# A change to a kernel

A Trainium2 kernel in raw Bass. Each change is traced through the code before it is run; then its result is given, and at the end why.

## The inputs

From the reference program:

~~~python
D_MODEL = 2048
BATCH = 1
SEQ = 256
DEPTH = 1
MIX_WIDTH = D_MODEL
RWKV_WIDTH = MIX_WIDTH // 2
CONV_WIDTH = MIX_WIDTH - RWKV_WIDTH
HEAD_DIM = 64
RWKV_HEADS = RWKV_WIDTH // HEAD_DIM
CONV_GROUPS = CONV_WIDTH // HEAD_DIM
CONV_K = 3
DECAY_LORA = max(32, int(round(1.8 * RWKV_WIDTH ** 0.5 / 32)) * 32)
AAA_LORA = max(32, int(round(1.8 * RWKV_WIDTH ** 0.5 / 32)) * 32)
GATE_LORA = max(32, int(round(0.6 * RWKV_WIDTH ** 0.8 / 32)) * 32)
RWKV_COLS = 3 * RWKV_WIDTH + DECAY_LORA + AAA_LORA + GATE_LORA
CONV_COLS = 3 * CONV_WIDTH
IN_COLS = RWKV_COLS + CONV_COLS
NORM_EPS = 1e-6
GN_EPS = 64e-5
PEER_HEADS = 8
N_KEYS = 128
N_EXPERTS = N_KEYS * N_KEYS
PEER_QUERY_DIM = 256
PEER_HALF = PEER_QUERY_DIM // 2
PEER_TOPK = 16
PEER_TOKEN_BLOCK = 128
kernel_name = 'hybrid_rwkv7_shortconv_peer_layer'
_drawn_inputs = setup_inputs
def setup_inputs(seed: int = 0) -> dict:
    key = jax.random.key(seed)
    ks = jax.random.split(key, 32)
    L, D = DEPTH, D_MODEL
    nrm = lambda k, shape, std: jax.random.normal(k, shape, jnp.float32) * std
    return {
        'x': nrm(ks[0], (BATCH, SEQ, D), 1.0),
        'c': nrm(ks[1], (BATCH, D), 1.0),
        'ada_w': nrm(ks[2], (L, D, 6 * D), 0.5 * D ** -0.5),
        'ada_b': nrm(ks[3], (L, 6 * D), 0.01),
        'pre_mix_w': 1.0 + nrm(ks[4], (L, D), 0.02),
        'post_mix_w': 1.0 + nrm(ks[5], (L, D), 0.02),
        'w_in': nrm(ks[6], (L, D, IN_COLS), D ** -0.5),
        'rwkv_mix': jax.random.uniform(ks[7], (L, RWKV_COLS), jnp.float32),
        'w0': -1.0 + nrm(ks[8], (L, RWKV_WIDTH), 0.5),
        'w_up': nrm(ks[9], (L, DECAY_LORA, RWKV_WIDTH), 0.1),
        'a0': nrm(ks[10], (L, RWKV_WIDTH), 0.1),
        'a_up': nrm(ks[11], (L, AAA_LORA, RWKV_WIDTH), 0.5 * AAA_LORA ** -0.5),
        'g_up': nrm(ks[12], (L, GATE_LORA, RWKV_WIDTH), GATE_LORA ** -0.5),
        'k_k': 0.85 + nrm(ks[13], (L, RWKV_WIDTH), 0.05),
        'k_a': 1.0 + nrm(ks[14], (L, RWKV_WIDTH), 0.05),
        'r_k': nrm(ks[15], (L, RWKV_HEADS, HEAD_DIM), 0.1),
        'ln_x_w': 1.0 + nrm(ks[16], (L, RWKV_WIDTH), 0.02),
        'ln_x_b': nrm(ks[17], (L, RWKV_WIDTH), 0.01),
        'conv_w': nrm(ks[18], (L, CONV_K, CONV_WIDTH), CONV_K ** -0.5),
        'conv_norm_w': 1.0 + nrm(ks[19], (L, CONV_WIDTH), 0.02),
        'w_out': nrm(ks[20], (L, MIX_WIDTH, D), MIX_WIDTH ** -0.5),
        'pre_ffn_w': 1.0 + nrm(ks[21], (L, D), 0.02),
        'post_ffn_w': 1.0 + nrm(ks[22], (L, D), 0.02),
        'w_q': nrm(ks[23], (L, D, PEER_HEADS * PEER_QUERY_DIM), D ** -0.5),
        'sub_keys_1': nrm(ks[24], (L, PEER_HEADS, N_KEYS, PEER_HALF), PEER_HALF ** -0.5),
        'sub_keys_2': nrm(ks[25], (L, PEER_HEADS, N_KEYS, PEER_HALF), PEER_HALF ** -0.5),
        'expert_u': nrm(ks[26], (L, N_EXPERTS, D), D ** -0.5),
        'expert_v': nrm(ks[27], (L, N_EXPERTS, D), (PEER_HEADS * PEER_TOPK) ** -0.5),
    }
def setup_inputs(seed=0):
    import zlib
    import numpy as np
    out = dict(_drawn_inputs(seed))
    spreads = {}
    factors = {'k_k': 2.943, 'ln_x_w': 3.373, 'ln_x_b': 5.758, 'post_ffn_w': 8.0}
    for name, (base, spread) in spreads.items():
        noise = np.random.default_rng([zlib.crc32(name.encode()), seed]).standard_normal(out[name].shape)
        drawn = base * np.exp(spread * noise) if base else spread * noise
        out[name] = __import__('jax').numpy.asarray(drawn.astype(out[name].dtype))
    for name, factor in factors.items():
        out[name] = (out[name] * factor).astype(out[name].dtype)
    return out
~~~

## The kernel

This version passes the check below. Parts that the changes do not touch are left out, as marked.

~~~python
from contextlib import ExitStack
import math
import numpy as np
import concourse.bass as bass
from concourse import mybir
ALU = mybir.AluOpType
ACT = mybir.ActivationFunctionType
AX = mybir.AxisListType
F32 = mybir.dt.float32
I32 = mybir.dt.int32
U32 = mybir.dt.uint32
BF16 = mybir.dt.bfloat16
P = 128
D = 2048
T = 256
TB = T // P
KC = D // P
VECS = 6
# ... lines 19 to 25 left out
R, K, V, B, C, X_ = range(6)
WSLOTS = 6
LORA = 3
PAIRS = 8
PC = 16
MIX_R, MIX_K, MIX_V, W0, A0, K_K, K_A, R_K, LN_W, LN_B, CW0, CW1, CW2, CN = range(14)
CH = 64
HALVES = (slice(0, CH), slice(CH, P))
NCH = T // CH
LEVELS = 6
# ... lines 36 to 52 left out
class Steps:
    def __init__(self, sem, names, lead=False):
        self.sem, self.names, self.per = sem, names.split(), len(names.split())
        assert len(set(self.names)) == self.per
        self.lead = self.per if lead else 0
        self.next = 0
    def at(self, name, i=0):
        return i * self.per + (self.lead + self.names.index(name) + 1)
    def done(self, ins, name):
        assert self.names[self.next % self.per] == name, (self.names[self.next % self.per], name)
        self.next += 1
        return ins.then_inc(self.sem, 1)
def build_layer(nc, x, cols, ada, w_in, w_tail, lora_up, keys,
                u_dense, u_rows, v_dense, v_rows, out):
    with ExitStack() as ctx:
        arena_size = 53200
        arena = ctx.enter_context(nc.sbuf_tensor("arena", [P, arena_size], F32))
        ps = ctx.enter_context(nc.psum_tensor("ps", [P, 4096], F32))
# ... lines 71 to 76 left out
        def view(a, *shape):
            n = int(np.prod(shape))
            v = arena[:, a:a + n]
            if len(shape) == 2:
# ... lines 81 to 86 stand in the diff
        def sem(name):
# ... lines 88 to 96 stand in the diff
        h2T = hT
        colp = new(NCOL)
        ident, ones = new(P), new(P)
# ... lines 100 to 106 stand in the diff
        modc = new(VECS, KC)
        s1c, s2c = new(KC), new(KC)
        gcol = new(2, KC)
# ... lines 110 to 130 left out
        pp, npp = [new(PC), new(PC)], new(PC)
        dz = new(3, T)
        dr, dk, dv = (dz[:, n, :] for n in range(3))
        zr, zk, zv = (new(T) for _ in range(3))
        ewa = new(2, T)
        reset = new(T)
        cs, cse, Wt, Wi, We = (new(T) for _ in range(5))
        kkr, kk2, rn, kk, kka, t1, kf, rk = (new(T) for _ in range(8))
        gT = [new(T), new(T)]
# ... lines 140 to 157 stand in the diff
        gw1 = new(D)
        junk_at = take(0)
        junk = new(D)
# ... lines 161 to 221 left out
        v0 = Steps(sem("vec_prologue"), "den rec silu " + " ".join(before_small(0)) + " xn0 xn1 " + " ".join(
            " ".join([n for n in group_sums(g) if n not in before_small(g)] +
                     (before_small(g + 1) if g + 1 < EG else []) + [f"m{g} s{g} n{g}"]) for g in range(EG)) +
            " zero dl0 dl1 dl2 ml0 ml1 ml2 res1 reset sg")
        a0 = Steps(sem("act_prologue"), "expc sq0 sq1 ln exp " + " ".join(f"e{k}" for k in range(0, KC, 2)) + " " +
# ... lines 227 to 245 stand in the diff
        p2 = Steps(sem("pe_output"), "gate1 " + " ".join(f"tr{k}" for k in range(0, KC, 2)) + " rows")
        m_sq = sem("mix_squares_summed")
# ... lines 248 to 265 left out
        turned, turn_out = sem("one_hot_turned"), sem("turned_one_hot_evacuated")
# ... lines 267 to 280 left out
        def early_free(eng, q):
# ... lines 282 to 284 left out
            eng.wait_ge(v0.sem, v0.at(f"d{g}_{pos}_1_1"))
# ... lines 286 to 290 left out
        def _(sp):
# ... lines 292 to 373 left out
        def _(pool):
            nconst = [0]
            def const(ins):
                nconst[0] += 1
# ... lines 378 to 384 stand in the diff
            const(nc.gpsimd.memset(bmean, 0.0))
            after()
# ... lines 387 to 407 left out
            for r in HALVES:
                for v, op, fill, step in ((identc, ALU.not_equal, 1.0, -1), (strict, ALU.is_gt, 0.0, 1), (incl, ALU.is_ge, 0.0, 1)):
                    after()
                    const(nc.gpsimd.affine_select(out=v[r, :], in_=v[r, :], compare_op=op, fill=fill, base=0,
                                                  pattern=[[step, CH]], channel_multiplier=-step))
# ... lines 413 to 422 stand in the diff
                    pool.wait_ge(z_out, j * 6 + (LORA + n + 1))
                    gn.done(tt(d, z[:, n, 0:T], z[:, n, 1:ZS], ALU.subtract), name)
                pool.wait_ge(vn.sem, vn.at("kkr", j))
                gn.done(tt(kk2, kkr, kkr, ALU.mult), "kk2")
# ... lines 427 to 446 stand in the diff
                    if m == 5:
                        pool.wait_ge(vm.sem, vm.at("c2", i))
                        gm.done(tt(cy, cy, z[:, B, 1:ZS], ALU.mult), "cyb")
                        pool.wait_ge(gm.sem, gm.at("cyb", i))
# ... lines 451 to 453 left out
                pool.wait_ge(vm.sem, vm.at("yc", i))
# ... lines 455 to 508 left out
        def _(act):
            act.dma_start(colp, cols).then_inc(cols_in, 16)
# ... lines 511 to 516 left out
            act.wait_ge(consts, NCONST)
# ... lines 518 to 529 left out
            def z_copy(m, dst):
                act.wait_ge(w_used, m + 1)
                nc.scalar.activation(dst, bank(6 + z_bank[0] % 2, 0, T), ACT.Copy).then_inc(z_out, 1)
                z_bank[0] += 1
            def z_copy_first(m, dst):
                act.wait_ge(w_used, m + 1)
                nc.scalar.activation(dst, bank(m, 0, T), ACT.Copy).then_inc(z_out, 1)
# ... lines 537 to 546 left out
            A = nc.scalar.activation
            flat = lambda v: v.rearrange("p a b -> p (a b)")
            def next_a(j, par):
                act.wait_ge(pn.sem, pn.at("wa", j))
                act.wait_ge(vn.sem, vn.at("npp", j))
                an.done(A(ewa[:, 0, :], bank(0, 0, T), ACT.Exp, bias=npp[:, W0:W0 + 1], scale=-1.0), "ew")
# ... lines 553 to 562 stand in the diff
                an.done(A(Wi, cs, ACT.Exp, scale=DECAY), "Wi")
                act.wait_ge(vn.sem, vn.at("cse", j))
                an.done(A(We, cse, ACT.Exp, scale=-DECAY), "We")
                act.wait_ge(pn.sem, pn.at("kks", j))
                an.done(A(rn, bank(1, 0, T), ACT.Ln, bias=cst[:, 2:3]), "lnk")
                act.wait_ge(an.sem, an.at("lnk", j))
                an.done(A(rn, rn, ACT.Exp, scale=-0.5), "rn")
            def act_round(i, par, last):
                tiles = [0]
                def copies(point):
                    while not last and tiles[0] < TILES_AT[point]:
                        t = tiles[0]
                        if t == 3:
                            act.wait_ge(gm.sem, gm.at("cyb", i))
                        z_copy(i * 6 + (LORA + 6 + t), z[:, t, 1:ZS])
# ... lines 578 to 617 stand in the diff
                copies("wa")
                act.wait_ge(pm.sem, pm.at("var", i))
                step("lny", rsy, bank(5, 0, T), ACT.Ln, bias=cst[:, 1:2])
                act.wait_ge(am.sem, am.at("lny", i))
# ... lines 622 to 666 left out
            for g in range(4):
                act.wait_ge(w_used, WOUT + 16 + 4 * (g + 1))
                for h in range(2):
                    nc.scalar.activation(qT[:, 4 * g + 2 * h:4 * g + 2 * h + 2, :], bank3(2 * (g % 2) + h, 2), ACT.Copy).then_inc(q_out, 1)
                if g == 0:
                    act.wait_ge(p2.sem, p2.at("rows"))
# ... lines 673 to 675 left out
                for b in range(TB):
                    act.wait_ge(sc_ps, 2 * g + b + 1)
                    nc.scalar.activation(scores[b][:, 4 * g:4 * g + 4, :], bank3(4 + 2 * (g % 2) + b, 4), ACT.Copy).then_inc(sc_out, 1)
            for j in range(NKEYS):
# ... lines 680 to 684 left out
                nc.scalar.activation(dense[:, :, j // 2, :, j % 2], bank(5 + j % 2, 0, T).rearrange("p (b t) -> p b t", b=TB), ACT.Copy).then_inc(tile_out, 1)
# ... lines 686 to 754 left out
        def _(pe):
            mm = nc.tensor.matmul
# ... lines 757 to 839 left out
            def next_b(j):
                pe.wait_ge(gn.sem, gn.at("kk2", j))
                pe.wait_ge(an.sem, an.at("gT", j))
# ... lines 843 to 860 left out
            def pe_round(i, par, last_round):
                S = pm
                state = [0]
                def fill(point):
                    while last_round and state[0] < OUT_AT[point]:
                        if state[0] == 0:
                            pe.wait_ge(vm.sem, (PAIRS - 1) * vm.per)
                            pe.wait_ge(z_out, LORA + 6 * PAIRS)
                        out_chunk(0, state[0])
                        state[0] += 1
                    while not last_round and state[0] < FILL_AT[point]:
                        t, e = divmod(state[0], 8)
                        slot, b = (LORA + t) % WSLOTS, 6 + (LORA + t) % 2
                        if e == 0:
                            pe.wait_ge(land[slot], i * 16 + 16 * ((LORA + 6 + t) // WSLOTS + 2))
                            pe.wait_ge(z_out, i * 6 + (LORA + 6 + t - 1))
                        last = eighth(slot, b, e)
# ... lines 878 to 991 stand in the diff
                fill("wa")
                pe.wait_ge(gm.sem, gm.at("sqy", i))
                S.done(mm(bank(5, 0, T), bmean, y, start=True, stop=True), "var")
# ... lines 995 to 1030 left out
            def rows(col, banks):
                for k in range(KC):
                    last = mm(bank(banks[k // 4], k % 4 * P, k % 4 * P + P), col[:, k:k + 1].broadcast_to([P, P]), ident, start=True, stop=True)
                return last
            pe.wait_ge(vm.sem, PAIRS * vm.per)
            pe.wait_ge(am.sem, PAIRS * am.per)
# ... lines 1037 to 1075 left out
                    pe.wait_ge(a2.sem, a2.at("rows"))
# ... lines 1077 to 1167 left out
            for j in range(NKEYS):
# ... lines 1169 to 1175 left out
                if j == D // P - 1:
                    rows(gcol[:, 1, :], (2, 3, 4, 7)).then_inc(gw2_ps, 1)
        @block.vector
        def _(dve):
            V = nc.vector
            tt, ts, stt = V.tensor_tensor, V.tensor_scalar, V.scalar_tensor_tensor
            dve.wait_ge(a0.sem, a0.at("expc"))
            v0.done(ts(tmp16, tmp16, 1.0, None, ALU.add), "den")
            dve.wait_ge(v0.sem, v0.at("den"))
# ... lines 1185 to 1194 left out
            def early_sums(g, lo, hi):
                for pos in range(lo, hi):
# ... lines 1197 to 1199 left out
                    for j in range(0 if pos else 1, 2):
                        k = 2 * pos + j
                        for v in range(2):
# ... lines 1203 to 1209 left out
                            else:
                                dve.wait_ge(v0.sem, v0.at(f"d{g}_{pos}_0_{v}" if j else f"d{g}_{pos - 1}_1_{v}"))
# ... lines 1212 to 1229 left out
            for n in range(LORA):
                dve.wait_ge(z_out, n + 1)
                if n == 0:
                    V.memset(zl[:, :, 0:1], 0.0).then_inc(zl_zero, 1)
                    dve.wait_ge(zl_zero, 1)
                v0.done(tt(dl[:, n, :], zl[:, n, 0:T], zl[:, n, 1:ZS], ALU.subtract), f"dl{n}")
            for n in range(LORA):
                dve.wait_ge(v0.sem, v0.at(f"dl{n}"))
                v0.done(stt(ml[:, n, :], dl[:, n, :], colp[:, C_ML + n:C_ML + n + 1], zl[:, n, 1:ZS], ALU.mult, ALU.add), f"ml{n}")
            v0.done(V.memset(reset, 1.0), "res1")
# ... lines 1240 to 1249 stand in the diff
                                      else colp[:, C_PP + j * PC:C_PP + (j + 1) * PC]), "pp")
                dve.wait_ge(vn.sem, vn.at("pp", j))
                vn.done(ts(npp, p_, -1.0, None, ALU.mult), "npp")
# ... lines 1253 to 1255 left out
                for n, (name, src, d, mx, o) in enumerate((("zr", "dr", dr, MIX_R, zr), ("zk", "dk", dk, MIX_K, zk), ("zv", "dv", dv, MIX_V, zv))):
                    dve.wait_ge(gn.sem, gn.at(src, j))
                    vn.done(stt(o, d, p_[:, mx:mx + 1], z[:, n, 1:ZS], ALU.mult, ALU.add), name)
                dve.wait_ge(vn.sem, vn.at("zk", j))
                vn.done(ts(kkr, zk, p_[:, K_K:K_K + 1], None, ALU.mult), "kkr")
            def next_b(j):
                dve.wait_ge(an.sem, an.at("ea", j))
                vn.done(ts(flat(ewa), flat(ewa), 1.0, None, ALU.add), "den")
                dve.wait_ge(vn.sem, vn.at("den", j))
                vn.done(V.reciprocal(flat(ewa), flat(ewa)), "sig")
                dve.wait_ge(vn.sem, vn.at("sig", j))
                vn.done(V.tensor_tensor_scan(cs, reset, ewa[:, 0, :], 0.0, ALU.mult, ALU.add), "cs")
                dve.wait_ge(vn.sem, vn.at("cs", j))
                vn.done(tt(cse, cs, ewa[:, 0, :], ALU.subtract), "cse")
            def next_c(j, par):
                p_ = pp[par]
                dve.wait_ge(an.sem, an.at("rn", j))
                vn.done(tt(kk, kkr, rn, ALU.mult), "kk")
                dve.wait_ge(vn.sem, vn.at("kk", j))
                vn.done(tt(kka, kk, ewa[:, 1, :], ALU.mult), "kka")
# ... lines 1276 to 1287 stand in the diff
                dve.wait_ge(mod_sum, i + h)
                V.tensor_reduce(modt[:, h * KC // 2:(h + 1) * KC // 2], ps[:, 1024:2048].rearrange("p (a b) -> p a b", b=P),
                                AX.X, ALU.add).then_inc(mod_red, 1)
            def vec_round(i, par, last):
# ... lines 1292 to 1295 left out
                def modulation():
                    n = tile[0]
                    k = 8 * par + n
                    dve.wait_ge(land[WSLOTS + n % 2], i * 64 + 16 * (A_BASE + n // 2 + 1))
                    if k:
# ... lines 1301 to 1320 stand in the diff
                    if m in (2, 3):
                        dve.wait_ge(S.sem, here(f"c{m - 2}"))
# ... lines 1323 to 1342 stand in the diff
                    reduce_half(0, i)
                if not last:
                    next_b(i + 1)
                dve.wait_ge(am.sem, am.at("rsy", i))
                S.done(tt(yc, yc, rsy, ALU.mult), "yn")
                dve.wait_ge(S.sem, here("yn"))
                S.done(ts(yc, yc, p_[:, LN_W:LN_W + 1], p_[:, LN_B:LN_B + 1], ALU.mult, ALU.add), "aff")
                dve.wait_ge(S.sem, here("aff"))
                S.done(tt(yc, yc, bon, ALU.add), "addb")
                dve.wait_ge(S.sem, here("addb"))
# ... lines 1353 to 1355 left out
                if par and not last:
                    reduce_half(1, i)
                    dve.wait_ge(mod_red, i + 3)
                    V.tensor_copy(mod_row(i), modt).then_inc(mod_out, 1)
# ... lines 1360 to 1413 left out
            def r(ins):
                nr[0] += 1
                return ins.then_inc(vr, 1)
# ... lines 1417 to 1495 left out
            dve.wait_ge(a2.sem, a2.at("rows"))
# ... lines 1497 to 1527 left out
            def add_row():
# ... lines 1529 to 1535 left out
                else:
                    dve.wait_ge(v_sum, n)
                    stt(total[b], row, w, total[b], ALU.mult, ALU.add).then_inc(v_sum, 1)
# ... lines 1539 to 1545 left out
            def finish(b):
# ... lines 1547 to 1549 left out
                for c in OUT_COLS:
                    stt(xf[:, b, c], ff[b][:, c], rstd[:, 12 + b:13 + b], xf[:, b, c], ALU.mult, ALU.add).then_inc(fin_v, 1)
# ... lines 1552 to 1584 left out
            while nsum[0] < TB * KTOP:
                add_row()
# ... lines 1587 to 1593 stand in the diff
OUT_AT = dict(atr=0, ktr=0, Xt0=0, T1_1=1, X1=2, Xt1=2, T1_2=3, X2=4, Xt2=4, T1_3=5, X3=6, Xt3=6, T1_4=7, X4=8, Xt4=8, T1_5=9, X5=10,
              qp=10, f=11, s2=12, s3=12, y=12, wa=13, end=14)
# ... lines 1596 to 1617 left out
def kernel(x, c, ada_w, ada_b, pre_mix_w, post_mix_w, w_in, rwkv_mix, w0, w_up, a0, a_up, g_up, k_k, k_a, r_k,
# ... lines 1619 to 1627 left out
    ab = f(ada_b)[0].reshape(VECS, D)
# ... lines 1629 to 1634 left out
    pp = np.stack([as_cols(v) for v in per], 2).reshape(P, PAIRS * PC)
    cols = np.concatenate([as_cols(f(pre_mix_w)[0]), as_cols(f(pre_ffn_w)[0]), as_cols(f(post_mix_w)[0]), as_cols(f(post_ffn_w)[0]),
# ... lines 1637 to 1672 left out
~~~

## The check

Each version is built for the chip and then run in the instruction-level simulator with its race detector on. The run must end, and the outputs must be finite and agree with the reference within bounds. A version can fail by a data race, a semaphore race, a deadlock, NaN or inf, wrong values, a read of memory that it has not written, or a refusal by the build. The simulator fills memory that was never written with NaN and refuses most reads of bytes that still belong to an earlier tile.

## Change 1, to the kernel above

~~~diff
--- before.py
+++ after.py
@@ -81,6 +81,8 @@
                 v = v.rearrange("p (a b) -> p a b", a=shape[0])
             if len(shape) == 3:
                 v = v.rearrange("p (a b c) -> p a b c", a=shape[0], b=shape[1])
+            if len(shape) == 4:
+                v = v.rearrange("p (a b c d) -> p a b c d", a=shape[0], b=shape[1], c=shape[2])
             return v
         def new(*shape):
             return view(take(int(np.prod(shape))), *shape)
@@ -88,9 +90,11 @@
             return ctx.enter_context(nc.semaphore(name))
         def bank(b, lo=0, hi=512):
             return ps[:, b * 512 + lo:b * 512 + hi]
-        def by_head(b):
-            v = ps[:, b * 512:(b + 2) * 512].rearrange("p (h c) -> p h c", h=2)[:, :, 0:P]
-            return v.rearrange("p h (a t) -> p h a t", a=2)
+        def two_banks(b, step=CH):
+            v = ps[:, b * 512:(b + 2) * 512].rearrange("p (q c) -> p q c", q=2)[:, :, 0:2 * step]
+            return v.rearrange("p q (a c) -> p q a c", a=2)
+        def bank_order(v):
+            return v.rearrange("p a q t -> p q a t")
         def bank3(b, n):
             return bank(b).rearrange("p (a b) -> p a b", a=n)
         hT = new(KC, T)
@@ -100,7 +104,7 @@
         front_at = take(0)
         lmask = new(LEVELS, CH)
         bones, bmean = new(P), new(P)
-        identc, strict, incl = new(CH), new(CH), new(CH)
+        identc, strict, incl, zeros = new(CH), new(CH), new(CH), new(CH)
         top[0] = max(top[0], front_at + 5 * TB * P)
         cst = new(4)
         silu_c, tmp16 = new(KC), new(KC)
@@ -140,18 +144,18 @@
         Gt, y, yc, bon, rsy = (new(T) for _ in range(5))
         u = new(T + 2)
         cy, csq, crs = new(T), new(T), new(T)
-        abr = new(NCH, P + CH)
-        ab, rt = abr[:, :, 0:P], abr[:, :, P:]
-        bb, kb, vb = (new(NCH, P) for _ in range(3))
-        LT = new(2, 2, CH)
+        abr = new(2, NCH, CH)
+        ab, rt = abr[:, 0, :, :], abr[:, 1, :, :]
+        bb, kb = new(NCH, CH), new(NCH, CH)
+        by_head, by_parity = new(2, 2, CH), new(2, 2, CH)
         LTm = [new(2, 2, CH) for _ in range(2)]
-        X, XT, T1 = new(2, 2, CH), new(NCH, CH), new(NCH, CH)
-        AKT = new(NCH, CH)
-        RBK = new(NCH, 2, CH)
-        vtok, btok, ktok = new(NCH, P), new(NCH, P), new(NCH, P)
-        UA = new(NCH, 2, P)
-        QPb = new(NCH, 2, P)
-        ET, Fw, St = new(2, P), new(3, P), new(2, P)
+        X, XT, T1 = new(2, 2, CH), new(2, 2, CH), new(2, 2, CH)
+        AKT = new(2, 2, CH)
+        RBK = new(2, 2, 2, CH)
+        vtok, btok, ktok = new(2, 2, CH), new(2, 2, CH), new(2, 2, CH)
+        UA = new(2, 2, 2, CH)
+        QPb = new(2, 2, 2, CH)
+        ET, Fw, St = new(2, CH), new(3, CH), new(2, CH)
         top[0] = g_at
         xs = new(TB, D)
         mixrow = new(TB, D)
@@ -227,19 +231,19 @@
                    " ".join(f"h{k}" for k in range(KC)) + " tanh za tg")
         p0 = Steps(sem("pe_prologue"), "w0 " + " ".join(f"tr{k}" for k in range(0, KC, 2)) + " " +
                    " ".join(f"c{g - 1} w{g}" for g in range(1, EG)) + f" c{EG - 1}")
-        vm = Steps(sem("vec_mixing"), "xa XT0 akt rk rbk bon " + " ".join(f"XT{m} c{m - 1}" for m in (1, 2, 3)) +
-                   " XT4 XT5 qp2 et g s2 s3 yc yn aff addb yg cout")
-        am = Steps(sem("act_mixing"), "lt vtok atok btok ktok X0 T1_1 u1 X1 T1_2 X2 T1_3 X3 T1_4 X4 T1_5 qp1 f0 f1 f2 lnc rsc y lny rsy")
-        pm = Steps(sem("pe_mixing"), "lt lts akt vtr atr btr ktr Xt0 u1 bon " + " ".join(f"T1_{m} X{m}" + (f" Xt{m}" if m < LEVELS - 1 else "") for m in range(1, LEVELS)) +
-                   " qp g_ et conv f s2 s3 y mean var")
+        vm = Steps(sem("vec_mixing"), "xa XT0 akt rk rbk bon " + " ".join(f"T1_{m} c{m - 1}" for m in (1, 2, 3)) +
+                   " T1_4 T1_5 qp2 et g s2 s3 y yc yn aff addb yg cout")
+        am = Steps(sem("act_mixing"), "lb la vtok atok btok ktok X0 u1 XT1 X1 XT2 X2 XT3 X3 XT4 X4 XT5 qp1 f0 f1 f2 lnc rsc yb lny rsy")
+        pm = Steps(sem("pe_mixing"), "lts lt akt vtr atr btr ktr Xt0 u1 bon " + " ".join(f"T1_{m} X{m}" + (f" Xt{m}" if m < LEVELS - 1 else "") for m in range(1, LEVELS)) +
+                   " qp g_ et f s2 conv yb s3 y mean var")
         gm = Steps(sem("pool_mixing"), "m1 u m2 m3 m4 m5 cyb csq sqy")
-        vn = Steps(sem("vec_next"), "pp npp zr zk zv kkr den sig cs cse kk kka t1 kf ab0 ab1 bb0 bb1 rk")
-        an = Steps(sem("act_next"), "ew ea gT vb0 vb1 Wt Wi We lnk rn")
+        vn = Steps(sem("vec_next"), "pp npp zr zk zv kkr den sig cs cse kk kka t1 kf ab bb rk")
+        an = Steps(sem("act_next"), "ew ea gT Wt Wi We lnk rn")
         pn = Steps(sem("pe_next"), "wa g kks", lead=True)
-        gn = Steps(sem("pool_next"), "dr dk dv kk2 kb0 kb1 rt")
+        gn = Steps(sem("pool_next"), "dr dk dv kk2 kb rt")
         mod_sum, mod_out = sem("modulation_turned"), sem("modulation_columns")
         mod_red = sem("modulation_half_reduced")
-        zeroed = sem("blocks_zeroed")
+        zeroed = sem("conv_start_zeroed")
         m_out = sem("mix_evacuated")
         a2 = Steps(sem("act_output"), "gw1 " + " ".join(f"lnm{b} expm{b} sx{b}0 sx{b}1 sx{b}2 sx{b}3 ln{b} exp{b}" for b in range(TB)) + " " + ACT_H + " rows")
         v2 = Steps(sem("vec_output"), "s2a s2 ga1 " + " ".join(f"sq{b} sb{b} mx{b}0 mx{b}1 mx{b}2 mx{b}3 {'m5 ga2 ' * b}sy{b} sz{b} xn{b}0 xn{b}1" for b in range(TB)) + " " + VEC_H)
@@ -378,7 +382,7 @@
                 ins.then_inc(consts, 1)
             def after():
                 pool.wait_ge(consts, nconst[0])
-            for t in (ident, lmask[:, :, :], identc, bones):
+            for t in (ident, lmask[:, :, :], identc, zeros, bones):
                 const(nc.gpsimd.memset(t, 0.0))
             for t in (ones, strict, incl):
                 const(nc.gpsimd.memset(t, 1.0))
@@ -413,10 +417,7 @@
             assert nconst[0] == NCONST, nconst[0]
             after()
             pool.wait_ge(v0.sem, v0.at(f"d{EG - 1}_{EPOS - 1}_1_1"))
-            for t in (ab, bb, kb, vb):
-                nc.gpsimd.memset(t[:, :, :], 0.0).then_inc(zeroed, 1)
             nc.gpsimd.memset(u[:, 0:2], 0.0).then_inc(zeroed, 1)
-            pool.wait_ge(zeroed, 5)
             tt = nc.gpsimd.tensor_tensor
             def next_a(j):
                 for n, (name, d) in enumerate((("dr", dr), ("dk", dk), ("dv", dv))):
@@ -427,20 +428,16 @@
             def next_b(j):
                 pool.wait_ge(an.sem, an.at("Wi", j))
                 pool.wait_ge(vn.sem, vn.at("kf", j))
-                for h in range(2):
-                    r = slice(h * 64, h * 64 + 64)
-                    pool.wait_ge(gn.sem, gn.at(("kk2", "kb0")[h], j))
-                    gn.done(tt(kb[r, :, r], kf[r, :].rearrange("p (c t) -> p c t", c=NCH),
-                               Wi[r, :].rearrange("p (c t) -> p c t", c=NCH), ALU.mult), f"kb{h}")
-                pool.wait_ge(gn.sem, gn.at("kb1", j))
+                gn.done(tt(kb, kf.rearrange("p (c t) -> p c t", c=NCH), Wi.rearrange("p (c t) -> p c t", c=NCH), ALU.mult), "kb")
                 gn.done(tt(rt, zr.rearrange("p (c t) -> p c t", c=NCH), Wt.rearrange("p (c t) -> p c t", c=NCH), ALU.mult), "rt")
             def pool_round(i, last):
-                pool.wait_ge(am.sem, am.at("lt", i))
                 flat = lambda v: v.rearrange("p a b c -> p (a b) c")
                 for m in range(1, LEVELS):
-                    if m > 2:
+                    if m <= 2:
+                        pool.wait_ge(am.sem, am.at(("lb", "la")[m - 1], i))
+                    else:
                         pool.wait_ge(pm.sem, pm.at(f"T1_{m - 2}", i))
-                    gm.done(tt(flat(LTm[m % 2]), flat(LT), lmask[:, m:m + 1, :].broadcast_to([P, NCH, CH]), ALU.mult), f"m{m}")
+                    gm.done(tt(flat(LTm[m % 2]), flat(by_parity if m % 2 else by_head), lmask[:, m:m + 1, :].broadcast_to([P, NCH, CH]), ALU.mult), f"m{m}")
                     if m == 1:
                         pool.wait_ge(z_out, i * 6 + (LORA + 6))
                         gm.done(tt(u[:, 2:], z[:, C, 1:ZS], z[:, X_, 1:ZS], ALU.mult), "u")
@@ -553,10 +550,6 @@
                 an.done(A(ewa[:, 1, :], bank(0, T), ACT.Exp, bias=npp[:, A0:A0 + 1], scale=-1.0), "ea")
                 act.wait_ge(pn.sem, pn.at("g", j))
                 an.done(A(gT[par], bank(1, 0, T), ACT.Copy), "gT")
-                act.wait_ge(vn.sem, vn.at("zv", j))
-                for h in range(2):
-                    r = slice(h * 64, h * 64 + 64)
-                    an.done(A(vb[r, :, r], zv[r, :].rearrange("p (c t) -> p c t", c=NCH), ACT.Copy), f"vb{h}")
             def next_b(j):
                 act.wait_ge(vn.sem, vn.at("cs", j))
                 an.done(A(Wt, cs, ACT.Exp, scale=-DECAY), "Wt")
@@ -578,40 +571,42 @@
                         tiles[0] += 1
                 def step(name, out, in_, func, **kw):
                     am.done(A(out, in_, func, **kw), name)
-                act.wait_ge(pm.sem, pm.at("lts", i))
-                step("lt", LT.rearrange("p a h t -> p h a t"), by_head(3), ACT.Copy)
-                act.wait_ge(pm.sem, pm.at("vtr", i))
-                step("vtok", flat(vtok), bank(0), ACT.Copy)
+                rows = lambda v: v.rearrange("p a b c -> p (a b) c")
+                whole = lambda v: v.rearrange("p a b c -> p (a b c)")
+                act.wait_ge(pm.sem, pm.at("lt", i))
+                step("lb", bank_order(by_parity), two_banks(2, P)[:, :, :, 0:CH], ACT.Copy)
+                step("la", whole(by_head), bank(1, 0, T), ACT.Copy)
                 act.wait_ge(pm.sem, pm.at("atr", i))
-                step("atok", UA[:, :, 1, :], bank3(1, NCH), ACT.Copy)
-                act.wait_ge(pm.sem, pm.at("btr", i))
-                step("btok", flat(btok), bank(0), ACT.Copy)
+                step("vtok", whole(vtok), bank(0, 0, T), ACT.Copy)
+                step("atok", rows(UA[:, :, :, 1, :]), bank(0, T).rearrange("p (a t) -> p a t", t=CH), ACT.Copy)
                 act.wait_ge(pm.sem, pm.at("ktr", i))
-                step("ktok", flat(ktok), bank(1), ACT.Copy)
+                step("btok", whole(btok), bank(0, 0, T), ACT.Copy)
+                step("ktok", whole(ktok), bank(0, T), ACT.Copy)
                 act.wait_ge(pm.sem, pm.at("Xt0", i))
-                step("X0", X.rearrange("p a b c -> p (a b c)"), bank(3, 0, T), ACT.Copy)
+                step("X0", whole(X), bank(1, 0, T), ACT.Copy)
+                act.wait_ge(pm.sem, pm.at("u1", i))
+                step("u1", rows(UA[:, :, :, 0, :]), bank(5, 0, T).rearrange("p (a t) -> p a t", t=CH), ACT.Copy)
                 for m in range(1, LEVELS):
-                    act.wait_ge(pm.sem, pm.at(f"T1_{m}", i))
-                    step(f"T1_{m}", T1.rearrange("p (a c) t -> p c a t", c=2), by_head(2), ACT.Copy)
-                    if m == 1:
-                        step("u1", UA[:, :, 0, :], bank3(5, NCH), ACT.Copy)
                     copies(f"T1_{m}")
+                    act.wait_ge(pm.sem, pm.at(f"X{m}", i))
+                    step(f"XT{m}", bank_order(XT), two_banks(4), ACT.Copy)
                     if m < LEVELS - 1:
                         act.wait_ge(pm.sem, pm.at(f"Xt{m}", i))
-                        step(f"X{m}", X.rearrange("p a b c -> p (a b c)"), bank(5, 0, T), ACT.Copy)
+                        step(f"X{m}", whole(X), bank(1, 0, T), ACT.Copy)
                 act.wait_ge(pm.sem, pm.at("qp", i))
-                step("qp1", QPb[:, 0:2, :, :].rearrange("p a b c -> p (a b c)"), bank(0), ACT.Copy)
+                step("qp1", QPb[:, 0, :, :, :].rearrange("p a b c -> p (a b c)"), bank(0, 0, T), ACT.Copy)
                 copies("qp")
                 act.wait_ge(pm.sem, pm.at("f", i))
                 for c in range(3):
                     w = (c + 1) * CH - 1
-                    step(f"f{c}", Fw[:, c, :], bank(4, c * P, c * P + P), ACT.Copy, scale=Wt[:, w:w + 1])
+                    step(f"f{c}", Fw[:, c, :], bank(c % 2, c // 2 * CH, c // 2 * CH + CH), ACT.Copy, scale=Wt[:, w:w + 1])
+                act.wait_ge(pm.sem, pm.at("conv", i))
                 step("lnc", crs, bank(1, 0, T), ACT.Ln, bias=cst[:, 0:1])
                 act.wait_ge(am.sem, am.at("lnc", i))
                 step("rsc", crs, crs, ACT.Exp, scale=-0.5)
                 copies("f")
-                act.wait_ge(pm.sem, pm.at("y", i))
-                step("y", y, bank(5, 0, T), ACT.Copy)
+                act.wait_ge(pm.sem, pm.at("yb", i))
+                step("yb", bank_order(y.rearrange("p (a q t) -> p a q t", a=2, q=2)), two_banks(2), ACT.Copy)
                 copies("y")
                 if not last:
                     next_a(i + 1, 1 - par)
@@ -878,114 +873,106 @@
                         if e == 7:
                             last.then_inc(w_used, 1)
                         state[0] += 1
-                def per_head(b, w, l, r, name):
-                    for c in range(NCH):
-                        for h in HALVES:
-                            last = mm(bank(b, c * w, c * w + w)[h], l[h, c, :], r(h, c), start=True, stop=True)
+                def quarters(out, l, r, name, blocks=tuple((a, q) for a in range(2) for q in range(2))):
+                    for a in range(2):
+                        for w, q in ((0, 0), (1, 1), (0, 1), (1, 0)):
+                            if (a, w) in blocks:
+                                last = mm(out(w, a, q), l(HALVES[w], a, q), r(HALVES[w], a, q), start=True, stop=True)
                     S.done(last, name)
-                def level(l, r, name):
+                def crosswise(b, w=CH):
+                    return lambda half, a, q: bank(b + half, a * w, a * w + w)[HALVES[q]]
+                def straight(b, w=CH):
+                    return lambda half, a, q: bank(b, (2 * a + q) * w, (2 * a + q) * w + w)[HALVES[half]]
+                def turned(b, at, t, name):
                     for a in range(2):
-                        for c, h in ((0, 0), (1, 1), (0, 1), (1, 0)):
-                            last = mm(bank(2 + c, a * CH, a * CH + CH)[HALVES[h]], l[HALVES[c], a, h, :], r[HALVES[c], a, h, :], start=True, stop=True)
+                        last = nc.tensor.transpose(bank(b, at + a * P, at + a * P + P), t(a), ident)
                     S.done(last, name)
-                def turned_pairs(b, name):
-                    for a in range(2):
-                        last = nc.tensor.transpose(bank(b, a * P, a * P + P), XT[:, 2 * a:2 * a + 2, :].rearrange("p a b -> p (a b)"), ident)
-                    S.done(last, name)
-                def turned(b, t, name):
-                    for c in range(NCH):
-                        last = nc.tensor.transpose(bank(b, c * P, c * P + P), t[:, c, :], ident)
-                    S.done(last, name)
-                pe.wait_ge(vn.sem, vn.at("bb1", i))
+                blocks_of = lambda t: lambda r, a, q: t[r, a, q, :]
+                chunks_of = lambda t: lambda r, a, q: t[r, 2 * a + q, :]
+                pair_of = lambda t: lambda a: t[:, 2 * a:2 * a + 2, :].rearrange("p a b -> p (a b)")
+                both = lambda r, a, q: abr[r, :, 2 * a + q, :]
+                pe.wait_ge(vn.sem, vn.at("bb", i))
                 if not par:
                     pe.wait_ge(mod_red, i + 2)
+                quarters(straight(1), chunks_of(bb), lambda r, a, q: ab[r, 2 * a + q, :], "lts")
                 pe.wait_ge(gn.sem, gn.at("rt", i))
-                def against(b, side, name):
-                    for c in range(NCH):
-                        for n, h in enumerate(HALVES):
-                            cols = abr[h, c, :].rearrange("p (g k) -> p g k", k=CH)
-                            last = mm(bank(b, c * P, c * P + P)[h], side[h, c, h], cols[:, 0:3:2, :] if n == 0 else cols[:, 1:3, :], start=True, stop=True)
-                    S.done(last, name)
-                against(2, bb, "lt")
-                for a in range(2):
-                    for c, h in ((0, 0), (1, 1), (0, 1), (1, 0)):
-                        r = HALVES[h]
-                        last = mm(bank(3 + h, a * CH, a * CH + CH)[HALVES[c]], bb[r, 2 * a + c, r], ab[r, 2 * a + c, r], start=True, stop=True)
-                S.done(last, "lts")
-                against(5, kb, "akt")
-                pe.wait_ge(an.sem, an.at("rn", i))
-                turned(0, vb, "vtr")
-                turned(1, ab, "atr")
+                quarters(crosswise(2, P), chunks_of(bb), both, "lt")
+                quarters(crosswise(4, P), chunks_of(kb), both, "akt")
+                turned(0, 0, lambda a: zv[:, a * P:(a + 1) * P], "vtr")
+                turned(0, T, pair_of(ab), "atr")
                 fill("atr")
-                pe.wait_ge(am.sem, am.at("vtok", i))
-                turned(0, bb, "btr")
                 pe.wait_ge(am.sem, am.at("atok", i))
-                turned(1, kb, "ktr")
+                turned(0, 0, pair_of(bb), "btr")
+                turned(0, T, pair_of(kb), "ktr")
                 fill("ktr")
                 pe.wait_ge(vm.sem, vm.at("rbk", i))
-                turned_pairs(3, "Xt0")
+                turned(1, 0, lambda a: XT[:, a, :, :].rearrange("p a b -> p (a b)"), "Xt0")
                 fill("Xt0")
-                per_head(5, P, AKT, lambda h, c: vtok[h, c, :], "u1")
-                pe.wait_ge(am.sem, am.at("btok", i))
+                quarters(straight(5), blocks_of(AKT), blocks_of(vtok), "u1")
+                pe.wait_ge(am.sem, am.at("ktok", i))
                 pe.wait_ge(vn.sem, vn.at("rk", i))
                 S.done(mm(bank(0, 0, T), bones, rk, start=True, stop=True), "bon")
                 for m in range(1, LEVELS):
                     pe.wait_ge(gm.sem, gm.at(f"m{m}", i))
                     pe.wait_ge(am.sem, am.at(f"X{m - 1}", i))
-                    level(LTm[m % 2], X, f"T1_{m}")
+                    quarters(crosswise(2), blocks_of(LTm[m % 2]), blocks_of(X), f"T1_{m}")
                     fill(f"T1_{m}")
-                    pe.wait_ge(am.sem, am.at(f"T1_{m}", i))
-                    per_head(4, CH, T1, lambda h, c: XT[h, c, :], f"X{m}")
+                    if m == 1:
+                        pe.wait_ge(am.sem, am.at("u1", i))
+                    pe.wait_ge(vm.sem, vm.at(f"T1_{m}", i))
+                    quarters(crosswise(4), blocks_of(T1), blocks_of(XT), f"X{m}")
                     fill(f"X{m}")
                     if m < LEVELS - 1:
-                        pe.wait_ge(vm.sem, vm.at(f"XT{m}", i))
-                        if m == 1:
-                            pe.wait_ge(am.sem, am.at("u1", i))
-                        turned_pairs(5, f"Xt{m}")
+                        pe.wait_ge(am.sem, am.at(f"XT{m}", i))
+                        turned(1, 0, lambda a: XT[:, a, :, :].rearrange("p a b -> p (a b)"), f"Xt{m}")
                         fill(f"Xt{m}")
-                pe.wait_ge(vm.sem, vm.at("XT5", i))
-                pe.wait_ge(am.sem, am.at("ktok", i))
-                for c in range(NCH):
-                    for h in HALVES:
-                        last = mm(bank(c // 2, (c % 2) * T, (c % 2) * T + T)[h], XT[h, c, :], UA[h, c, :, :].rearrange("p a b -> p (a b)"), start=True, stop=True)
-                S.done(last, "qp")
+                pe.wait_ge(am.sem, am.at("XT5", i))
+                quarters(lambda half, a, q: bank(a, q * P, q * P + P)[HALVES[half]], blocks_of(XT),
+                         lambda r, a, q: UA[r, a, q, :, :].rearrange("p a b -> p (a b)"), "qp")
                 fill("qp")
                 pe.wait_ge(vm.sem, vm.at("qp2", i))
                 pe.wait_ge(am.sem, am.at("qp1", i))
-                for c in range(1, NCH):
-                    last = mm(bank(2, c * CH, c * CH + CH), QPb[:, c, 1, :], RBK[:, c, 0, :], start=True, stop=True)
-                S.done(last, "g_")
-                for c in (1, 2):
-                    last = mm(bank(5, (c - 1) * P, c * P), QPb[:, c, 1, :], btok[:, c, :], start=True, stop=True)
-                S.done(last, "et")
-                pe.wait_ge(gm.sem, gm.at("csq", i))
-                S.done(mm(bank(1, 0, T), bmean, csq, start=True, stop=True), "conv")
-                for c in range(3):
-                    mm(bank(4, c * P, c * P + P), btok[:, c, :], QPb[:, c, 0, :], start=True, stop=False)
-                    last = mm(bank(4, c * P, c * P + P), ktok[:, c, :], vtok[:, c, :], start=False, stop=True)
+                sent = lambda n: lambda r, a, q: QPb[r, a, q, n, :]
+                quarters(crosswise(2), sent(1), lambda r, a, q: RBK[r, a, q, 0, :], "g_")
+                quarters(lambda half, a, q: bank(4 + half, 0, CH)[HALVES[q]], sent(1), blocks_of(btok), "et", ((0, 1), (1, 0)))
+                for a in range(2):
+                    for l, r, first in ((btok, sent(0), True), (ktok, blocks_of(vtok), False)):
+                        for w, q in ((0, 0), (1, 1), (0, 1), (1, 0)):
+                            if (a, w) != (1, 1):
+                                last = mm(bank(w, a * CH, a * CH + CH)[HALVES[q]], l[HALVES[w], a, q, :], r(HALVES[w], a, q), start=first, stop=not first)
                 S.done(last, "f")
                 fill("f")
                 pe.wait_ge(am.sem, am.at("f2", i))
                 pe.wait_ge(vm.sem, vm.at("et", i))
-                S.done(mm(bank(3, 0, P), ET[:, 0, :], Fw[:, 0, :], start=True, stop=True), "s2")
+                for r in HALVES:
+                    last = mm(bank(4, 0, CH)[r], ET[r, 1, :], Fw[r, 0, :], start=True, stop=True)
+                S.done(last, "s2")
+                pe.wait_ge(gm.sem, gm.at("csq", i))
+                S.done(mm(bank(1, 0, T), bmean, csq, start=True, stop=True), "conv")
                 fill("s2")
+                pe.wait_ge(vm.sem, vm.at("g", i))
+                for a in range(2):
+                    for l, n, first in ((sent(0), 0, True), (blocks_of(vtok), 1, False)):
+                        for w, q in ((0, 0), (1, 1), (0, 1), (1, 0)):
+                            last = mm(bank(2 + w, a * CH, a * CH + CH)[HALVES[q]], l(HALVES[w], a, q), RBK[HALVES[w], a, q, n, :], start=first, stop=not first)
+                S.done(last, "yb")
                 pe.wait_ge(vm.sem, vm.at("s2", i))
-                S.done(mm(bank(3, P, 2 * P), ET[:, 1, :], St[:, 0, :], start=True, stop=True), "s3")
+                for r in HALVES:
+                    last = mm(bank(4, CH, P)[r], ET[r, 0, :], St[r, 0, :], start=True, stop=True)
+                S.done(last, "s3")
                 fill("s3")
                 pe.wait_ge(vm.sem, vm.at("s3", i))
                 for c in range(NCH):
-                    o = bank(5, c * CH, c * CH + CH)
-                    if c:
-                        mm(o, Fw[:, 0, :] if c == 1 else St[:, c - 2, :], Gt[:, c * CH:(c + 1) * CH], start=True, stop=False)
-                    mm(o, QPb[:, c, 0, :], RBK[:, c, 0, :], start=(c == 0), stop=False)
-                    last = mm(o, vtok[:, c, :], RBK[:, c, 1, :], start=False, stop=True)
+                    for r in HALVES:
+                        before = (zeros[r, :], Fw[r, 0, :], St[r, 0, :], St[r, 1, :])[c]
+                        last = mm(bank(5, c * CH, c * CH + CH)[r], before, Gt[r, c * CH:(c + 1) * CH], start=True, stop=True)
                 S.done(last, "y")
+                fill("y")
+                pe.wait_ge(vm.sem, vm.at("y", i))
+                S.done(mm(bank(4, 0, T), bmean, y, start=True, stop=True), "mean")
                 if par and not last_round:
                     pe.wait_ge(ada_used, i * 8 + 8)
                     turn_half(0)
-                fill("y")
-                pe.wait_ge(am.sem, am.at("y", i))
-                S.done(mm(bank(4, 0, T), bmean, y, start=True, stop=True), "mean")
                 if not last_round:
                     pe.wait_ge(am.sem, am.at("lnc", i))
                     next_a(i + 1)
@@ -1240,10 +1227,12 @@
             dve.wait_ge(v0.sem, v0.at("res1"))
             v0.done(V.memset(reset.rearrange("p (c t) -> p c t", c=NCH)[:, :, 0:1], 0.0), "reset")
             dve.sem_inc(mod_red, 2)
-            dve.wait_ge(zeroed, 5)
+            dve.wait_ge(zeroed, 1)
             chunked = lambda v: v.rearrange("p (c t) -> p c t", c=NCH)
             flat = lambda v: v.rearrange("p a b -> p (a b)")
+            rows = lambda v: v.rearrange("p a b c -> p (a b) c")
             every = lambda v: v.rearrange("p (a b) -> p a b", a=1).broadcast_to([P, NCH, CH])
+            each = lambda v: v.rearrange("p (a b c) -> p a b c", a=1, b=1).broadcast_to([P, 2, 2, CH])
             def next_a(j, par, first=False):
                 p_ = pp[par]
                 vn.done(V.tensor_copy(p_, colp[:, bass.ds(j * PC + C_PP, PC)] if not isinstance(j, int)
@@ -1276,12 +1265,9 @@
                 vn.done(ts(t1, ewa[:, 1, :], -1.0, p_[:, K_A:K_A + 1], ALU.add, ALU.mult), "t1")
                 dve.wait_ge(vn.sem, vn.at("t1", j))
                 vn.done(stt(kf, t1, 1.0, zk, ALU.add, ALU.mult), "kf")
-                for h in range(2):
-                    r = slice(h * 64, h * 64 + 64)
-                    vn.done(stt(ab[r, :, r], chunked(kk)[r], -1.0, chunked(We)[r], ALU.mult, ALU.mult), f"ab{h}")
-                for h in range(2):
-                    r = slice(h * 64, h * 64 + 64)
-                    vn.done(tt(bb[r, :, r], chunked(kka)[r], chunked(Wi)[r], ALU.mult), f"bb{h}")
+                vn.done(stt(ab, chunked(kk), -1.0, chunked(We), ALU.mult, ALU.mult), "ab")
+                dve.wait_ge(vn.sem, vn.at("kka", j))
+                vn.done(tt(bb, chunked(kka), chunked(Wi), ALU.mult), "bb")
                 dve.wait_ge(vn.sem, vn.at("kf", j))
                 vn.done(stt(rk, zr, p_[:, R_K:R_K + 1], kf, ALU.mult, ALU.mult), "rk")
             def reduce_half(h, i):
@@ -1301,20 +1287,20 @@
                         dve.wait_ge(ada_used, i * 8 + n)
                     ada_tile(acc, WSLOTS + n % 2, k)
                     tile[0] += 1
-                dve.wait_ge(pm.sem, pm.at("lt", i))
-                S.done(tt(XT, bank3(2, NCH)[:, :, 0:CH], every(lmask[:, 0, :]), ALU.mult), "xa")
+                dve.wait_ge(pm.sem, pm.at("lts", i))
+                S.done(tt(rows(XT), bank3(1, 2 * NCH)[:, 0:NCH, :], every(lmask[:, 0, :]), ALU.mult), "xa")
                 dve.wait_ge(S.sem, here("xa"))
-                S.done(tt(XT, XT, every(identc), ALU.add), "XT0")
+                S.done(tt(rows(XT), rows(XT), every(identc), ALU.add), "XT0")
                 dve.wait_ge(pm.sem, pm.at("akt", i))
-                S.done(tt(AKT, bank3(5, NCH)[:, :, 0:CH], every(strict), ALU.mult), "akt")
-                S.done(tt(RBK[:, :, 1, :], bank3(5, NCH)[:, :, CH:], every(incl), ALU.mult), "rk")
-                S.done(tt(RBK[:, :, 0, :], bank3(2, NCH)[:, :, CH:], every(incl), ALU.mult), "rbk")
+                S.done(tt(bank_order(AKT), two_banks(4, P)[:, :, :, 0:CH], each(strict), ALU.mult), "akt")
+                S.done(tt(bank_order(RBK[:, :, :, 1, :]), two_banks(4, P)[:, :, :, CH:], each(incl), ALU.mult), "rk")
+                S.done(tt(bank_order(RBK[:, :, :, 0, :]), two_banks(2, P)[:, :, :, CH:], each(incl), ALU.mult), "rbk")
                 modulation()
                 dve.wait_ge(pm.sem, pm.at("bon", i))
                 S.done(tt(bon, bank(0, 0, T), zv, ALU.mult), "bon")
                 for m in range(1, LEVELS):
-                    dve.wait_ge(pm.sem, pm.at(f"X{m}", i))
-                    S.done(tt(flat(XT), bank(4, 0, T), flat(XT), ALU.add), f"XT{m}")
+                    dve.wait_ge(pm.sem, pm.at(f"T1_{m}", i))
+                    S.done(tt(bank_order(T1), two_banks(2), each(identc), ALU.add), f"T1_{m}")
                     if m == 1:
                         dve.wait_ge(gm.sem, gm.at("u", i))
                         S.done(ts(cy, u[:, 0:T], p_[:, CW0:CW0 + 1], None, ALU.mult), "c0")
@@ -1323,20 +1309,23 @@
                         S.done(stt(cy, u[:, m - 1:m - 1 + T], p_[:, CW0 + m - 1:CW0 + m], cy, ALU.mult, ALU.add), f"c{m - 1}")
                     modulation()
                 dve.wait_ge(pm.sem, pm.at("qp", i))
-                S.done(V.tensor_copy(QPb[:, 2:4, :, :].rearrange("p a b c -> p (a b c)"), bank(1)), "qp2")
+                S.done(V.tensor_copy(QPb[:, 1, :, :, :].rearrange("p a b c -> p (a b c)"), bank(1, 0, T)), "qp2")
                 dve.wait_ge(pm.sem, pm.at("et", i))
-                S.done(tt(ET[:, :, :], bank(5, 0, 2 * P).rearrange("p (a b) -> p a b", a=2),
-                          ident.rearrange("p (a b) -> p a b", a=1).broadcast_to([P, 2, P]), ALU.add), "et")
-                S.done(tt(chunked(Gt)[:, 1:, :], chunked(bank(2, 0, T))[:, 1:, :], rt[:, 1:, :], ALU.add), "g")
+                S.done(tt(ET, ps[:, 2048:3072].rearrange("p (a b) -> p a b", a=2)[:, :, 0:CH],
+                          identc.rearrange("p (a b) -> p a b", a=1).broadcast_to([P, 2, CH]), ALU.add), "et")
+                S.done(tt(bank_order(Gt.rearrange("p (a q t) -> p a q t", a=2, q=2)), two_banks(2), bank_order(rt.rearrange("p (a q) t -> p a q t", q=2)), ALU.add), "g")
                 modulation()
                 for c, name in ((1, "s2"), (2, "s3")):
                     dve.wait_ge(pm.sem, pm.at(name, i))
                     w = (c + 1) * CH - 1
-                    S.done(stt(St[:, c - 1, :], bank(3, (c - 1) * P, c * P), Wt[:, w:w + 1], Fw[:, c, :], ALU.mult, ALU.add), name)
+                    S.done(stt(St[:, c - 1, :], bank(4, (c - 1) * CH, c * CH), Wt[:, w:w + 1], Fw[:, c, :], ALU.mult, ALU.add), name)
                 modulation()
                 assert tile[0] == 8
                 if not last:
                     next_a(i + 1, 1 - par)
+                dve.wait_ge(pm.sem, pm.at("y", i))
+                dve.wait_ge(am.sem, am.at("yb", i))
+                S.done(tt(y, bank(5, 0, T), y, ALU.add), "y")
                 dve.wait_ge(pm.sem, pm.at("mean", i))
                 S.done(tt(yc, y, bank(4, 0, T), ALU.subtract), "yc")
                 if par and not last:
@@ -1587,7 +1576,7 @@
             gate_total(1)
             finish(0)
             finish(1)
-NCONST = 53
+NCONST = 54
 WOUT = LORA + 6 * PAIRS
 FILL_AT = dict(atr=2, ktr=4, Xt0=5, T1_1=6, X1=7, Xt1=9, T1_2=10, X2=11, Xt2=13, T1_3=14, X3=15, Xt3=17, T1_4=18, X4=19, Xt4=21, T1_5=22, X5=24,
                qp=26, f=28, s2=30, s3=32, y=34, wa=38, end=48)
~~~

### Trace

1. Hunks in order.
- `view` takes 4-D shapes. `by_head(b)` becomes `two_banks(b, step)`, and `bank_order` is added.
- `zeros` joins the constants.
- Block-diagonal `ab`, `bb`, `kb` become compact and `vb` is removed. `by_head`/`by_parity` replace `LT`, and many buffers are resized.
- The `Steps` name lists change.
- Pool: `zeros` memset, one `zeroed` increment, one `kb` op, masks from two sources.
- ACT: `vb` copies removed; evacuations moved among banks 0 to 5.
- PE: all pair matmuls become 64-row quarters; `yb`, `zeros` and the moved `turn_half(0)` appear.
- DVE: `ab`, `bb`, T1 plus identity, `et`, `g`, and a new `y` addition.
- `NCONST` 53 to 54.

2. Names against code. ACT emits lb, la, vtok, atok, btok, ktok, X0, u1, XT1, X1 ... XT4, X4, XT5, qp1, f0 to f2, lnc, rsc, yb, lny, rsy, as listed. DVE emits xa, XT0, akt, rk, rbk, bon, then T1_1 c0, T1_2 c1, T1_3 c2, T1_4, T1_5, qp2, et, g, s2, s3, y, yc. PE emits lts, lt, akt ... qp, g_, et, f, s2, conv, yb, s3, y, mean, as listed. Pool emits kb, rt. The asserts hold.

3. Constants. One tensor was added to the memset tuple, so the count is 54. The zeroed family has one increment, and DVE waits for 1. Old ACT got its `vb` ordering through `vn.at("zv")`, so no ACT wait on 5 was needed. `front_at` holds 384+256+256 = 896 words, under the 1280 reserved. Net buffer growth is negative.

4. Does the layout stay consistent? `lts` goes through `straight(1)`: partition half = head, column block 2a+parity, so XT0 and `by_head` are [head, a, parity]. `lt` through `crosswise(2, P)` puts head in the bank and parity in the partition half, so `by_parity`, `RBK` and `AKT` are [parity, a, head]. The transpose of XT[:, a] gives X0 as [parity, a, head]. T1_1 contracts `LTm[1]` (from `by_parity`) with X0, both parity; its output is bank 2+parity, partition head, so T1 is [head, a, parity], matching XT0. X1 lands in bank 4+head, partition parity, so XT1 is [parity, a, head].

5. Level 2: X1 is [head, a, parity] and `LTm[0]` comes from `by_head`; they match. Middle trip m=3: `LTm[1]`, parity again. Last trip m=5: odd, so XT5 is [parity, a, head], which is what `qp` pairs with `UA`. T1 + `identc` gives (T1+I)^T XT, equal to the old product plus XT. `identc` has its diagonal in both halves.

6. `qp` writes bank a, columns q*128, so `QPb[:, a]` is bank a's first 256 columns. `et` with blocks (0,1),(1,0): chunk 1 to bank 5, chunk 2 to bank 4, so ET[:,1] is chunk 1 and ET[:,0] chunk 2; s2 reads `ET[r, 1, :]` and s3 `ET[r, 0, :]`. `f` puts chunk 2a+w in bank w, column a*64; ACT reads `bank(c % 2, c // 2 * CH ...)` for c=0,1,2. All agree, and chunk 3 is never read.

7. Accumulation bits. In `f` and `yb`, for one a, the first matmuls target distinct (bank, 64-partition) pairs, and their followers come next. The a=1 `start=True` clears only a finished group. The Trainium skill's PSUM page says the clear covers bank times the written quadrants, so no open group is lost. The final `y` adds `zeros` for chunk 0, so bank 5 is fully written.

8. Row tiles in one bank. Crosswise forms give each row half its own bank. `straight`, `qp`, `s2`, `s3`, `y` put row half w in partition half w, so the quadrants differ. The same PSUM page measured TensorE row-tile collision on one bank times quadrant; none occurs here.

9. Bank reuse.
- Bank 1 for `lts`: the wait on `bb` follows `rn`, which follows `lnk`.
- Xt0 in bank 1: `rbk` is after `xa`, and `atok` is after `la`.
- Banks 2,3 for T1_1: the same two waits cover `lb` and `rbk`.
- Bank 5 for u1: after `rbk`; X1 waits `am.at("u1")`.
- Bank 0: btr waits `atok`, bon waits `ktok`, and qp has `bon` covered by T1_5.
- Banks 2,3: `g_` is after T1_5; `yb` is after `g`; `turn_half(0)` is after `vm.at("y")`, itself after `am.at("yb")`.
- Bank 4: s2 after `et`, mean after `y`. Bank 1: conv after f2, next_a after lnc.

10. SBUF reads. u1 needs `vtok`, but the `vtok` wait was removed; `atok` is a later ACT step and PE waited for it. `vtr` reads `zv` after `bb`, which is later than `zv` on DVE. `kb` and `rt` are independent Pool ops; PE waits for the later. DVE `bb` reads `kka`, with its own wait. `g_` and `yb` use QPb and RBK after qp1/qp2. T1 is rewritten only after pm T1_{m}, issued after X_{m-1} completed. `mean` waits for DVE's `y`.

11. Do ACT and DVE share a bank? `la` and `xa` both read bank 1; `lb` and `rbk` both read banks 2,3; no wait separates them. The PSUM page says even two reads at once collide on silicon. Both are reads, so no bytes race. `xa` can start at lts, while `la` follows the full lt and `lb`; `rbk` follows akt and two DVE ops while `lb` starts at lt. Overlap is unlikely, but not excluded by order. This remains a possible fault.

12. Cycles. ACT now runs `copies("T1_m")` before XT_m, and PE's Xt_m needs XT_m. Tile 0 finishes at state 8, inside fill Xt1 (7 to 9); tile 1 at 16, inside Xt3; tile 2 at 24, inside X5. A copy of tile 0 at T1_1 or of tile 1 at T1_3 would wait on a fill that needs the later XT_m. `TILES_AT` is left out. Tile 0 at T1_2 and tile 1 at T1_4 would be clear, and tile 2 even at T1_5 is clear, since fill X5 precedes the wait for XT5. The printed lines show no cycle. For the tail: ACT `yb` needs DVE only up to `g`; DVE `y` follows its next_a, whose z tiles come from ACT copies that do not need DVE `y`; PE issues mean, then `turn_half(0)`, and DVE reduces after `yc`.

13. Operands. `both` is [64, 2, 64] into a 128-column output, like the old strided `cols`. DVE patterns stay at four dims with at most one PSUM tensor input; `et` and `g` have one each. Pool touches SBUF only. `UA[:, :, :, 0, :]` merges (a b), since 256 = 2*128.

14. Weighing. The layout alternation, flags, names and bank hand-overs all close. Open are the read/read bank sharing of step 11 and the unseen `TILES_AT` of step 12. The riskiest new access is `yb` in banks 2,3 after `g`, closed by `pe.wait_ge(vm.sem, vm.at("g", i))`. The forecast is a pass.

Verdict before the run: it passes the check (chance of passing: 80 in 100).

### Result

The version failed with a data race.

~~~text
PsumBankConflict: PSUM bank conflict (core 0): Activation READ(ps) and the earlier DVE READ(ps) both use PSUM bank 1, partitions 0-31, and nothing orders them: the earlier instruction is DVE instruction #166 and engine Activation is only synchronized with DVE instructions through #164.
Prior Instruction I-12504 : DVE TensorTensor wait:S[pe_mixing]>=R[DVE_tmp_12501] out=[dt.float32@arena_set+42364:[[53200, 128], [1, 256]]] in=[dt.float32@ps_set+512:[[4096, 128], [1, 256]], dt.float32@arena_set+4660:[[53200, 128], [0, 4], [1, 64]]] op=AluOpType.mult  update:S[vec_mixing]++1
Current Instruction I-3755 : ACT Activation out=[dt.float32@arena_set+41084:[[53200, 128], [1, 256]]] in=[dt.float32@ps_set+512:[[4096, 128], [1, 256]], 0, 1, 0] func=ActivationFunctionType.Copy  update:S[act_mixing]++1
~~~

## Trying a fix

Step 11 already found this fault. ACT's `la` (I-3755) and DVE's `xa` (I-12504, DVE instruction #166) both read bank 1, yet Activation knows DVE only through #164. `la` needs a wait on `xa`, and `rbk`, the same slip in banks 2 and 3, one on `lb`.

~~~diff
--- before.py
+++ after.py
@@ -576,4 +576,5 @@
                 act.wait_ge(pm.sem, pm.at("lt", i))
                 step("lb", bank_order(by_parity), two_banks(2, P)[:, :, :, 0:CH], ACT.Copy)
+                act.wait_ge(vm.sem, vm.at("xa", i))
                 step("la", whole(by_head), bank(1, 0, T), ACT.Copy)
                 act.wait_ge(pm.sem, pm.at("atr", i))
@@ -1295,4 +1296,5 @@
                 S.done(tt(bank_order(AKT), two_banks(4, P)[:, :, :, 0:CH], each(strict), ALU.mult), "akt")
                 S.done(tt(bank_order(RBK[:, :, :, 1, :]), two_banks(4, P)[:, :, :, CH:], each(incl), ALU.mult), "rk")
+                dve.wait_ge(am.sem, am.at("lb", i))
                 S.done(tt(bank_order(RBK[:, :, :, 0, :]), two_banks(2, P)[:, :, :, CH:], each(incl), ALU.mult), "rbk")
                 modulation()
~~~

`la` now starts after `xa` in bank 1, and `rbk` after `lb` in banks 2 and 3. `xa` needs only `lts` and `lb` only `lt`, so the two waits form no cycle, and no step count changes. The other printed ACT and DVE reads of one bank are separated by PE steps. What remains is the left-out `TILES_AT`: a tile copy placed too early could still block. A pass is the likelier outcome. Chance of passing: 80 in 100.

The patched version passed the check.

The run confirms that the two waits together clear the check; neither was run alone, so the need for the `lb` wait rests on the code, and the patched version was not run on a chip. The patch cures the fault with completion waits. It gives up the overlap of `la` with `xa` and of `rbk` with `lb`. The forecast's doubt about the left-out `TILES_AT` did not come true in this run.

## Why change 1 failed

Two engines on one PSUM bank and the same partitions must be ordered, reads included; the message states it. The passing kernel had separate banks: ACT's `lt` read `by_head(3)`, banks 3 and 4, while `xa` and `rbk` read bank 2.

The PSUM page measured ScalarE and VectorE reads of one bank and quadrant at once: an error status and mostly wrong data. A chip is harmed whenever the two reads overlap (not run).

The trace in hindsight. Step 11 found the exact pair and wrote "no wait separates them". It kept the pair as a possible fault, but played it down with "Both are reads, so no bytes race" and "Overlap is unlikely, but not excluded by order". It assumed that likely timing could stand in for an order. The check's data race class includes a PSUM bank conflict, and the PSUM page cited in that step covers read against read. The printed waits `pm.at("lts", i)` and `pm.at("lt", i)` already showed that neither reader waits for the other.

Step 14 repeated the error by listing the pair as open and forecasting a pass. Step 9 checked each bank against its next PE writer, but not reader against reader.

The second pair in step 11, `lb` with `rbk` in banks 2 and 3, is also unordered in the failing version, though the message does not name it.

To carry over. When a change moves PSUM results between banks, list every PE, ACT and DVE access to each bank, reads included, and require a semaphore path between any two accesses of different engines that share a bank and a 32-partition quadrant. Two readers that each wait only on a PE step are not thereby ordered with each other; a PE step between them orders them only if it waits for the first reader and the second reader waits for it.
